# A change to a kernel

A Trainium2 kernel in raw Bass for eight cores. Each change is traced through the code before it is run; then its result is given, and at the end why.

## The reference

~~~python
import jax, jax.numpy as jnp
from jax import lax
D_MODEL = 1024
BATCH = 4
SEQ = 8192
DEPTH = 2
CHUNK = 64
EXPAND = 2
E_A = EXPAND * D_MODEL // 2
E_B = EXPAND * D_MODEL // 2
A_GROUPS = 8
A_BLOCK = 128
B_GROUPS = 8
CONV_WIDTH = 31
PLE_DIM = 256
NORM_EPS = 1e-6
LN_EPS = 1e-5
N_IN = 3 * E_A + 3 * E_B + 2 * D_MODEL
SPLIT_IDX = [E_A, 2 * E_A, 3 * E_A, 3 * E_A + E_B, 3 * E_A + 2 * E_B,
             3 * E_A + 3 * E_B, 3 * E_A + 3 * E_B + D_MODEL]
def _rmsnorm(x, g):
    xf = x.astype(jnp.float32)
    y = xf * lax.rsqrt(jnp.mean(xf * xf, axis=-1, keepdims=True) + NORM_EPS)
    return (y * g.astype(jnp.float32)).astype(x.dtype)
def _normalize(x):
    xf = x.astype(jnp.float32)
    mu = jnp.mean(xf, axis=-1, keepdims=True)
    var = jnp.mean(jnp.square(xf - mu), axis=-1, keepdims=True)
    return (xf - mu) * lax.rsqrt(var + LN_EPS)
def _chunk_causal_mask():
    c = jnp.arange(A_BLOCK) // CHUNK
    return c[:, None] >= c[None, :]
def _spatial_gating_branch(u, v, z, ln_g, ln_b, ws, bs):
    b_, s_, _ = v.shape
    v = (_normalize(v) * ln_g.astype(jnp.float32) + ln_b.astype(jnp.float32)).astype(u.dtype)
    ws = jnp.where(_chunk_causal_mask()[None], ws, jnp.zeros_like(ws))
    vb = v.reshape(b_, s_ // A_BLOCK, A_BLOCK, A_GROUPS, E_A // A_GROUPS)
    mixed = jnp.einsum('gij,bnjgc->bnigc', ws, vb) + bs.T[:, :, None]
    mixed = mixed.reshape(b_, s_, E_A)
    return u * mixed * jax.nn.silu(z)
def _conformer_conv_branch(a, a_gate, z, conv_w, conv_b, gn_g, gn_b):
    h = a * jax.nn.sigmoid(a_gate)
    h = lax.conv_general_dilated(
        h, conv_w[:, None, :].astype(h.dtype), window_strides=(1,),
        padding=[(CONV_WIDTH - 1, 0)], dimension_numbers=('NWC', 'WIO', 'NWC'),
        feature_group_count=E_B) + conv_b
    b_, s_, _ = h.shape
    hn = _normalize(h.reshape(b_, s_, B_GROUPS, E_B // B_GROUPS)).reshape(b_, s_, E_B)
    hn = (hn * gn_g.astype(jnp.float32) + gn_b.astype(jnp.float32)).astype(a.dtype)
    return jax.nn.silu(hn) * jax.nn.silu(z)
def setup_inputs(seed: int = 0) -> dict:
    key = jax.random.key(seed)
    ks = jax.random.split(key, 20)
    f32 = jnp.float32
    nrm = lambda k, shape, scale: jax.random.normal(k, shape, f32) * scale
    return {
        "x": nrm(ks[0], (BATCH, SEQ, D_MODEL), 1.0),
        "p": nrm(ks[1], (DEPTH, BATCH, SEQ, PLE_DIM), 1.0),
        "norm_g": 1.0 + nrm(ks[2], (DEPTH, D_MODEL), 0.05),
        "w_in": nrm(ks[3], (DEPTH, D_MODEL, N_IN), D_MODEL ** -0.5),
        "b_in": nrm(ks[4], (DEPTH, N_IN), 0.02),
        "a_ln_g": 1.0 + nrm(ks[5], (DEPTH, E_A), 0.05),
        "a_ln_b": nrm(ks[6], (DEPTH, E_A), 0.02),
        "a_ws": nrm(ks[7], (DEPTH, A_GROUPS, A_BLOCK, A_BLOCK), A_BLOCK ** -0.5),
        "a_bs": 1.0 + nrm(ks[8], (DEPTH, A_GROUPS, A_BLOCK), 0.1),
        "b_conv_w": nrm(ks[9], (DEPTH, CONV_WIDTH, E_B), CONV_WIDTH ** -0.5),
        "b_conv_b": nrm(ks[10], (DEPTH, E_B), 0.02),
        "b_gn_g": 1.0 + nrm(ks[11], (DEPTH, E_B), 0.05),
        "b_gn_b": nrm(ks[12], (DEPTH, E_B), 0.02),
        "w_pa": nrm(ks[13], (DEPTH, E_A, D_MODEL), E_A ** -0.5),
        "w_pb": nrm(ks[14], (DEPTH, E_B, D_MODEL), E_B ** -0.5),
        "w_out": nrm(ks[15], (DEPTH, D_MODEL, D_MODEL), D_MODEL ** -0.5),
        "ple_norm_g": 1.0 + nrm(ks[16], (DEPTH, D_MODEL), 0.05),
        "w_ple_gate": nrm(ks[17], (DEPTH, D_MODEL, D_MODEL), D_MODEL ** -0.5),
        "w_ple": nrm(ks[18], (DEPTH, PLE_DIM, D_MODEL), PLE_DIM ** -0.5),
        "final_g": 1.0 + nrm(ks[19], (D_MODEL,), 0.05),
    }
def reference(x, p, norm_g, w_in, b_in, a_ln_g, a_ln_b, a_ws, a_bs, b_conv_w, b_conv_b,
              b_gn_g, b_gn_b, w_pa, w_pb, w_out, ple_norm_g, w_ple_gate, w_ple, final_g):
    for i in range(DEPTH):
        h = _rmsnorm(x, norm_g[i])
        proj = jnp.einsum('bsd,dn->bsn', h, w_in[i]) + b_in[i]
        u, v, za, ab, ab_gate, zb, g_a, g_b = jnp.split(proj, SPLIT_IDX, axis=-1)
        y_a = _spatial_gating_branch(jax.nn.gelu(u), jax.nn.gelu(v), za,
                                     a_ln_g[i], a_ln_b[i], a_ws[i], a_bs[i])
        y_b = _conformer_conv_branch(ab, ab_gate, zb, b_conv_w[i], b_conv_b[i],
                                     b_gn_g[i], b_gn_b[i])
        merged = (jax.nn.sigmoid(g_a) * jnp.einsum('bse,ed->bsd', y_a, w_pa[i])
                  + jax.nn.sigmoid(g_b) * jnp.einsum('bse,ed->bsd', y_b, w_pb[i]))
        x = x + jnp.einsum('bsd,de->bse', merged, w_out[i])
        ple_gate = jax.nn.sigmoid(jnp.einsum('bsd,de->bse', _rmsnorm(x, ple_norm_g[i]), w_ple_gate[i]))
        x = x + ple_gate * jnp.einsum('bsk,kd->bsd', p[i], w_ple[i])
    return _rmsnorm(x, final_g)
~~~

## The kernel

This version passes the check below. Parts that the changes do not touch are left out, as marked.

~~~python
import numpy as np
from contextlib import ExitStack
import concourse.bass as bass
import concourse.mybir as mybir
from concourse.bass_utils import run_bass_kernel_spmd
F32 = mybir.dt.float32
BF16 = mybir.dt.bfloat16
AF = mybir.ActivationFunctionType
ALU = mybir.AluOpType
NCORES = 8
D = 1024
T = 512
PRE = 128
HW = 32
# ... lines 15 to 23 left out
NSB = NBL + 2
NL = 2
WIN_OFF = dict(u=0, v=1024, za=2048, ab=3072, gt=4096, zb=5120, ga=6144, gb=7168)
BCH = {k: v // 128 for k, v in WIN_OFF.items()}
# ... lines 28 to 31 left out
C_CB = 176
C_GNG = 192
C_GNB = 208
# ... lines 35 to 39 left out
class Ring:
# ... lines 41 to 45 left out
    def take(self):
        s = self.slots[self.i % len(self.slots)]
        self.i += 1
        self.uses[s] += 1
        return s, self.uses[s] - 1
class Norm:
    def __init__(self, idx, bk, src, nt, gcol, dst):
        self.idx, self.bk, self.src, self.nt, self.gcol, self.dst = idx, bk, src, nt, gcol, dst
# ... lines 54 to 56 left out
        self.bk = {}
        self.w = {}
class Pass:
    def __init__(self, f, l, nt, tile, last):
        self.f, self.l, self.nt, self.tile, self.last = f, l, nt, tile, last
        self.xb = f % 2
        self.nb = nt // 128
        self.xl, self.pl = 16 * (f // 2 + f % 2), 16 * (f // 2 + 1)
        self.bk = {}
# ... lines 66 to 68 left out
        self.halo = self.own_halo = self.halo_norm = None
        self.head = self.tail = 0
class Plan:
    def __init__(self, ntile):
        self.banks = Ring(8)
# ... lines 74 to 97 left out
        first.halo = first.own_halo = Halo(0, self.norm(('xh', 0), HW, C_NG, 'Bhh'))
# ... lines 99 to 102 left out
    def norm(self, src, nt, gcol, dst):
        n = Norm(self.norms, self.banks.take(), src, nt, gcol, dst)
        self.norms += 1
        return n
    def norm1(self, p):
        p.n1 = self.norm(('x', p.xb), p.nt, C_NG + p.l * 8, ('Bh', p.xb))
    def final(self, p):
        p.nf = self.norm(('x', p.xb), p.nt, C_FG, ('x', p.xb))
    def group(self, p, name, c, *wkey):
        p.bk[name, c] = self.banks.take()
        if wkey:
            self.used(p.w[wkey], p.bk[name, c])
    def used(self, w, bk):
        w['last'] = bk
    def load(self, p, *key):
        s, use = self.slots.take()
# ... lines 119 to 124 left out
        p.w[key] = dict(key=key, p=p, slot=s, use=use, first=first, at=16 * (self.casts if first else self.loads)[s],
                        last=None)
        self.wseq.append(p.w[key])
    def half(self, p, name, hh):
        self.load(p, name, hh)
        for m in range(4):
            self.group(p, name, hh * 4 + m, name, hh)
    def glu_half(self, p, hh):
        for name in ('gt', 'ab'):
            self.half(p, name, hh)
            if p.own_halo:
                for m in range(4):
                    p.own_halo.bk[name, hh * 4 + m] = self.banks.take()
                    self.used(p.w[name, hh], p.own_halo.bk[name, hh * 4 + m])
    def tail(self, p):
        self.half(p, 'pg', 0)
        self.load(p, 'ple')
        for c in range(4):
            self.group(p, 'ple', c, 'ple')
        self.half(p, 'pg', 1)
        for c in range(4, 8):
            self.group(p, 'ple', c, 'ple')
    def layer(self, p):
        q = p.prev
        p.vb0 = self.vblocks
        self.vblocks += p.nb
        self.half(p, 'u', 0)
        if q:
            self.n2(q)
        self.half(p, 'u', 1)
        self.half(p, 'za', 0)
        if q:
            self.tail(q)
        else:
            self.setup = [self.banks.take() for i in range(4)]
        self.half(p, 'za', 1)
        for hh in range(2):
            self.load(p, 'v', hh)
            for b in range(p.nb):
                self.group(p, 'v', (hh, b), 'v', hh)
            if hh == 0 and q and q.l == 1:
                self.final(q)
            if hh == 0 and q and q.tile is None:
                self.halo_of_1 = Halo(1, self.norm(('x', q.xb, q.nt - HW), HW, C_NG + 8, 'Bhh'))
# ... lines 169 to 177 stand in the diff
                self.half(p.halo, 'gt', hh)
                self.half(p.halo, 'ab', hh)
        for hh in range(2):
            self.load(p, 'cw', hh)
            self.banks.among(range(4))
            for c in range(4 * hh, 4 * hh + 4):
                self.group(p, 'cv', c, 'cw', hh)
            self.banks.among(range(4, 8))
            for name in (('ga', 0), ('pa', 0), 'var', ('ga', 1)) if hh == 0 else (('pa', 1), ('gb', 0), 'var', ('gb', 1)):
                if name == 'var':
                    for c in range(4 * hh, 4 * hh + 4):
                        self.group(p, 'var', c)
                    if hh == 0 and p.next:
                        self.norm1(p.next)
                else:
                    self.half(p, *name)
        self.banks.among(range(8))
        for name in ('pb', 'out'):
            for hh in range(2):
                self.half(p, name, hh)
        if not p.next:
            self.n2(p)
    def n2(self, p):
        p.n2 = self.norm(('x', p.xb), p.nt, C_PLEG + p.l * 8, ('Bh', p.xb))
def build_program(ntile):
# ... lines 203 to 222 left out
    def sb(name, shape, dt):
        return es.enter_context(nc.sbuf_tensor(name, shape, dt))
    def sem(name):
        return es.enter_context(nc.semaphore(name))
    xT = [sb("xT0", [128, 8, T], F32), sb("xT1", [128, 8, T], F32)]
    Bh = [sb("Bh0", [128, 8, T], BF16), sb("Bh1", [128, 8, T], BF16)]
    Bu = sb("Bu", [128, 8, T], BF16)
    Bv = sb("Bv", [128, 8, T], BF16)
    By = sb("By", [128, 8, T], BF16)
    F16 = sb("F16", [128, 8, T], F32)
    wring = sb("wring", [128, NS, 4096], BF16)
    sig = sb("sig", [128, 8, T], F32)
    tmp = sb("tmp", [128, 2, T], F32)
    sdev = sb("sdev", [128, 4, T], F32)
    rstd = sb("rstd", [128, 2, T], F32)
    br = sb("br", [128, 8, T], BF16)
    hglu = sb("hglu", [128, 8, HW + T], BF16)
    tails = sb("tails", [128, 2, 8, HW], BF16)
    xh = sb("xh", [128, 8, HW], F32)
    Bhh = sb("Bhh", [128, 8, HW], BF16)
    sigh = sb("sigh", [128, 8, HW], F32)
    hsh = sb("hsh", [128, 4, 4, HW + T], BF16)
    pbf = sb("pbf", [128, 2, 2, T], BF16)
    consts = sb("consts_sb", [128, NCOL], F32)
    wsTbf = sb("wsTbf", [128, 1024], BF16)
    Ct = sb("Ct", [128, 1024], F32)
    bv2 = sb("bv2", [128, 1024], BF16)
    Eb = sb("Eb", [128, 128], BF16)
    mask = sb("mask_sb", [128, 32], F32)
    ones_bf = sb("ones_bf", [128, 128], BF16)
# ... lines 253 to 258 stand in the diff
    banks = [es.enter_context(nc.psum_tensor("ps%d" % i, [128, 512], F32)) for i in range(8)]
    filled = [sem("filled%d" % i) for i in range(8)]
    done = [sem("done%d" % i) for i in range(8)]
    wload = [sem("wload%d" % s) for s in range(NS)]
# ... lines 263 to 271 left out
    setup_dve = sem("setup_dve")
# ... lines 273 to 276 left out
    normed = sem("normed")
    za_done = sem("za_done")
    vstat = sem("vstat")
    bstat = sem("bstat")
    vsqrt = sem("vsqrt")
    vscale = sem("vscale")
# ... lines 283 to 308 left out
    Bh1flat = Bh[1][:].rearrange("p a t -> p (a t)")
    ws1, bv1 = Bh1flat[:, 0:1024], Bh1flat[:, 1024:2048]
    ct1 = sdev[:].rearrange("p a t -> p (a t)")[:, 0:1024]
    hsh_flat = hsh[:].rearrange("p a b t -> p (a b t)")
    cw_stage = [hsh_flat[:, 0:4096], hsh_flat[:, 4096:8192]]
    gv = F16[:].rearrange("p (b h) t -> p b (h t)", h=2)
# ... lines 315 to 321 stand in the diff
        t0 = n.src[2] if len(n.src) > 2 else 0
        return xT[n.src[1]][:, kc, t0:t0 + n.nt]
    def norm_out(n, kc):
        if n.dst == 'Bhh':
            return Bhh[:, kc, :]
        return (Bh if n.dst[0] == 'Bh' else xT)[n.dst[1]][:, kc, :n.nt]
# ... lines 328 to 334 left out
    for w in plan.wseq:
        if w['first']:
            back_at[widx(w)] = (w['slot'], w['at'])
# ... lines 338 to 341 left out
    for w in plan.wseq:
        w['after'] = holder[w['slot']]
        holder[w['slot']] = w
    def wview(s, nk=8):
        if nk == 8:
            return wring[:, s, :].rearrange("p (k n) -> p k n", k=8)
        return wring[:, s, 0:2048].rearrange("p (k n) -> p k n", k=2)
    def loaded(h, w):
        h.wait_ge((wcast if w['first'] else wload)[w['slot']], w['at'])
    def tensor_program(h):
        def group(bk, wv, m, rhs, nt, nk=8):
            b, k = bk
            if k:
                h.wait_ge(done[b], k)
            for kc in range(nk):
                ins = h.matmul(banks[b][:, :nt], lhsT=wv[:, kc, m * 128:(m + 1) * 128], rhs=rhs[:, kc, :nt],
                               start=(kc == 0), stop=(kc == nk - 1))
            ins.then_inc(filled[b])
        def halfblock(p, name, hh, rhs, nt):
            w = p.w[name, hh]
            loaded(h, w)
            for m in range(4):
                group(p.bk[name, hh * 4 + m], wview(w['slot']), m, rhs, nt)
        def halfblock_by_k(p, name, rhs, ready, base):
            w = p.w[name, 0]
            loaded(h, w)
            wv = wview(w['slot'])
# ... lines 369 to 380 left out
        def norm(n):
# ... lines 382 to 384 left out
            for kc in range(8):
                h.wait_ge(squares, 8 * n.idx + kc + 1)
# ... lines 387 to 389 left out
        def setup():
            h.wait_ge(setup_dve, SETUP_ALL)
            for i, (b, k) in enumerate(plan.setup):
                l, hh = divmod(i, 2)
                if k:
                    h.wait_ge(done[b], k)
                h.matmul(banks[b][:, :], lhsT=ones_bf[:], rhs=(ws1 if l else wsTbf)[:, hh * 512:(hh + 1) * 512],
                         start=True, stop=True).then_inc(filled[b])
        def glu_half(p, hh):
            for name in ('gt', 'ab'):
                halfblock(p, name, hh, Bh[p.xb], p.nt)
                if p.own_halo:
                    if name == 'gt' and hh == 0:
                        h.wait_ge(normed, 8 * p.own_halo.n.idx + 8)
                    for m in range(4):
                        group(p.own_halo.bk[name, hh * 4 + m], wview(p.w[name, hh]['slot']), m, Bhh, HW)
        def values(p, hh):
            w = p.w['v', hh]
            loaded(h, w)
            wv = wview(w['slot'])
            for blk in range(p.nb):
                b, k = p.bk['v', (hh, blk)]
                if k:
                    h.wait_ge(done[b], k)
                for kc in range(8):
                    h.matmul(banks[b][:, :], lhsT=Bh[p.xb][:, kc, blk * 128:(blk + 1) * 128], rhs=wv[:, kc, :],
# ... lines 416 to 424 stand in the diff
                for blk in range(p.nb):
                    ins = h.matmul(banks[b][:, blk * 128:(blk + 1) * 128], lhsT=vhat[:, blk, g * 128:(g + 1) * 128],
                                   rhs=wsTbf[:, g * 128:(g + 1) * 128], start=True, stop=True)
                ins.then_inc(filled[b])
        def conv_half(p, hh):
# ... lines 430 to 433 left out
            for q in range(4):
# ... lines 435 to 437 left out
                for j in range(8):
                    for g in range(4):
                        o = q * 1024 + j * 128 + g * 32
                        ins = h.matmul(banks[b][32 * g:32 * g + 32, :nt], lhsT=wring[:, w['slot'], o:o + 32],
                                       rhs=hsh[:, q, g, HW - 4 * j:HW - 4 * j + nt], start=(j == 0), stop=(j == 7),
# ... lines 443 to 458 left out
        def tail(p):
            halfblock_by_k(p, 'pg', Bh[p.xb], normed, 8 * p.n2.idx)
            w = p.w['ple',]
            loaded(h, w)
            h.wait_ge(pload[p.xb], p.pl)
            for c in range(4):
                group(p.bk['ple', c], wview(w['slot'], 2), c, pbf[:, p.xb], p.nt, 2)
            halfblock(p, 'pg', 1, Bh[p.xb], p.nt)
            for c in range(4, 8):
                group(p.bk['ple', c], wview(w['slot'], 2), c, pbf[:, p.xb], p.nt, 2)
        def layer(p):
            q, hb = p.prev, Bh[p.xb]
            h.wait_ge(normed, 8 * p.n1.idx + 8)
            halfblock(p, 'u', 0, hb, p.nt)
            if q:
                norm(q.n2)
            halfblock(p, 'u', 1, hb, p.nt)
            halfblock(p, 'za', 0, hb, p.nt)
# ... lines 477 to 480 left out
            halfblock(p, 'za', 1, hb, p.nt)
            if q and q.l < p.l:
                h.wait_ge(swapped, 16 * 3)
            values(p, 0)
            if q and q.nf:
                norm(q.nf)
            if p.halo_norm:
                norm(p.halo_norm.n)
# ... lines 489 to 496 stand in the diff
                for hh in range(2):
                    halfblock(p.halo, 'gt', hh, Bhh, HW)
                    halfblock(p.halo, 'ab', hh, Bhh, HW)
            conv_half(p, 0)
            halfblock(p, 'ga', 0, hb, p.nt)
            centre_half(p, 0)
            h.wait_ge(mix_done, 8 * p.f + 8)
            halfblock(p, 'pa', 0, Bu, p.nt)
# ... lines 505 to 507 left out
            halfblock(p, 'ga', 1, hb, p.nt)
            conv_half(p, 1)
            halfblock(p, 'pa', 1, Bu, p.nt)
            centre_half(p, 1)
            halfblock(p, 'gb', 0, hb, p.nt)
            variance_half(p, 1)
            halfblock(p, 'gb', 1, hb, p.nt)
            halfblock_by_k(p, 'pb', By, cy, 8 * p.f)
            halfblock(p, 'pb', 1, By, p.nt)
            halfblock_by_k(p, 'out', Bu, merged, 8 * p.f)
            halfblock(p, 'out', 1, Bu, p.nt)
        h.wait_ge(setup_dve, SETUP_SMALL)
        norm(passes[0].n1)
        norm(passes[0].halo.n)
        for p in passes:
            layer(p)
        norm(p.n2)
# ... lines 525 to 530 stand in the diff
            r = n.idx % 2
            h.wait_ge(filled[b], k + 1)
            if n.idx >= 2:
                h.wait_ge(normed, 8 * (n.idx - 1))
            h.activation(out=rstd[:, r, :nt], in_=banks[b][:, :nt], func=AF.Ln, bias=eps[:, 0:1],
# ... lines 536 to 540 left out
        def squares_loaded(p):
            if p.f:
                h.wait_ge(xload[p.xb], p.xl)
# ... lines 544 to 556 left out
        def glu_half(p, hh):
            for m in range(4):
                c = hh * 4 + m
                b, k = p.bk['gt', c]
                h.wait_ge(filled[b], k + 1)
                if p.prev:
                    h.wait_ge(x_done, 8 * p.prev.f + c + 1)
                h.activation(out=sig[:, c, :p.nt], in_=banks[b][:, :p.nt], func=AF.Sigmoid,
                             bias=bcol(p.l, BCH['gt'] + c)).then_inc(done[b])
            if p.own_halo:
                halo_half(p.own_halo, hh)
        def halo_half(o, hh):
            for c in range(4 * hh, 4 * hh + 4):
                b, k = o.bk['gt', c]
                h.wait_ge(filled[b], k + 1)
                h.activation(out=sigh[:, c, :], in_=banks[b][:, :HW], func=AF.Sigmoid,
                             bias=bcol(o.l, BCH['gt'] + c)).then_inc(done[b])
        def gate_half(p, name, hh):
            prior = dict(ga='ab', gb='pa')[name]
            for c in range(4 * hh, 4 * hh + 4):
# ... lines 577 to 580 left out
                h.activation(out=sig[:, c, :p.nt], in_=banks[b][:, :p.nt], func=AF.Sigmoid,
                             bias=bcol(p.l, BCH[name] + c)).then_inc(done[b])
        def conv_copy_half(p, hh):
            for c in range(4 * hh, 4 * hh + 4):
# ... lines 585 to 590 left out
                h.activation(out=br[:, c % 4, :p.nt], in_=banks[b][:, :p.nt], func=AF.Identity,
                             bias=ccol(C_CB, p.l, c)).then_inc(cev)
        def conv_square_half(p, hh):
            for c in range(4 * hh, 4 * hh + 4):
                b, k = p.bk['cv', c]
                h.wait_ge(centred, 8 * p.f + c + 1)
                h.activation(out=br[:, 4 + c % 4, :p.nt], in_=banks[b][:, :p.nt], func=AF.Square,
# ... lines 598 to 603 stand in the diff
                h.activation(out=sdev[:, c % 4, :nt], in_=banks[b][:, :nt], func=AF.Ln,
                             bias=eps[:, 1:2]).then_inc(done[b])
                h.wait_ge(done[b], k + 1)
                h.activation(out=sdev[:, c % 4, :nt], in_=sdev[:, c % 4, :nt], func=AF.Exp,
                             scale=-0.5).then_inc(cexp)
        def conv_silu_half(p, hh):
            for c in range(4 * hh, 4 * hh + 4):
                b, k = p.bk['cv', c]
                h.wait_ge(done[b], k + 1)
                h.activation(out=br[:, c % 4, :p.nt], in_=sdev[:, c % 4, :p.nt], func=AF.Silu,
                             bias=ccol(C_GNB, p.l, c), scale=ccol(C_GNG, p.l, c)).then_inc(csilu)
        def u_half(p, hh):
            for c in range(4 * hh, 4 * hh + 4):
                b, k = p.bk['u', c]
                h.wait_ge(filled[b], k + 1)
                h.activation(out=Bu[:, c, :p.nt], in_=banks[b][:, :p.nt], func=AF.Gelu_apprx_tanh,
                             bias=bcol(p.l, BCH['u'] + c)).then_inc(done[b])
        def za_half(p, hh):
            for c in range(4 * hh, 4 * hh + 4):
# ... lines 623 to 628 left out
                h.activation(out=br[:, c % 4, :p.nt], in_=banks[b][:, :p.nt], func=AF.Silu,
                             bias=bcol(p.l, BCH['za'] + c)).then_inc(done[b])
# ... lines 631 to 636 left out
                h.activation(out=sig[:, c, :p.nt], in_=banks[b][:, :p.nt], func=AF.Sigmoid).then_inc(done[b])
        def v_half(p, hh):
            for blk in range(p.nb):
                b, k = p.bk['v', (hh, blk)]
                h.wait_ge(filled[b], k + 1)
                h.activation(out=gv[:, blk, hh * 512:(hh + 1) * 512], in_=banks[b][:, :],
                             func=AF.Gelu_apprx_tanh).then_inc(done[b])
        def v_normalize(p):
            for blk in range(p.nb):
                h.wait_ge(bstat, p.vb0 + blk + 1)
                h.activation(out=bsd[:, blk, 0:1], in_=bmv[:, blk, 1:2], func=AF.Sqrt,
                             bias=eps[:, 1:2]).then_inc(vsqrt)
                h.wait_ge(vscale, 2 * (p.vb0 + blk + 1))
                h.activation(out=vhat[:, blk, :], in_=gv[:, blk, :], func=AF.Identity,
                             bias=bsd[:, blk, 1:2], scale=bsd[:, blk, 0:1]).then_inc(vhat_done)
        def layer(p):
            q = p.prev
            u_half(p, 0)
            if q:
                rsqrt(q.n2)
            u_half(p, 1)
# ... lines 658 to 663 left out
            if p.halo_norm:
                squares_result(p.halo_norm.n, q)
            v_half(p, 0)
            if q and q.nf:
                rsqrt(q.nf)
# ... lines 669 to 676 stand in the diff
                h.wait_ge(filled[b], k + 1)
                h.activation(out=Bv[:, c, :p.nt], in_=banks[b][:, :p.nt], func=AF.Silu,
                             bias=bcol(p.l, BCH['zb'] + c)).then_inc(done[b])
            if p.halo and not p.own_halo:
                halo_half(p.halo, 0)
# ... lines 682 to 688 left out
            conv_square_half(p, 0)
            conv_rsqrt_half(p, 0)
            if p.next:
                rsqrt(p.next.n1)
# ... lines 693 to 700 stand in the diff
            squares_out(p)
        h.wait_ge(setup_dve, SETUP_SMALL)
        squares_loaded(passes[0])
        rsqrt(passes[0].n1)
# ... lines 705 to 715 left out
    def vector_program(h):
        def norm(n):
            r = n.idx % 2
            h.wait_ge(lnexp, n.idx + 1)
            for kc in range(8):
                h.scalar_tensor_tensor(
                    out=norm_out(n, kc), in0=norm_in(n, kc), scalar=consts[:, n.gcol + kc:n.gcol + kc + 1],
                    in1=rstd[:, r, :n.nt], op0=ALU.mult, op1=ALU.mult).then_inc(normed)
        def glu_half(p, hh):
            if p.tile is not None:
                head_copy(p, hh)
            if p.f:
                h.wait_ge(copies[hh], HALF_COPIES * p.f)
            for c in range(4 * hh, 4 * hh + 4):
                b, k = p.bk['ab', c]
                bg, kg = p.bk['gt', c]
                h.wait_ge(filled[b], k + 1)
                h.wait_ge(done[bg], kg + 1)
                h.scalar_tensor_tensor(
                    out=hglu[:, c, HW:HW + p.nt], in0=banks[b][:, :p.nt], scalar=bcol(p.l, BCH['ab'] + c),
                    in1=sig[:, c, :p.nt], op0=ALU.add, op1=ALU.mult).then_inc(done[b])
        def halo_half(o, hh):
            for c in range(4 * hh, 4 * hh + 4):
                b, k = o.bk['ab', c]
                bg, kg = o.bk['gt', c]
                h.wait_ge(filled[b], k + 1)
                h.wait_ge(done[bg], kg + 1)
                h.scalar_tensor_tensor(
                    out=tails[:, o.l, c, :], in0=banks[b][:, :HW], scalar=bcol(o.l, BCH['ab'] + c),
                    in1=sigh[:, c, :], op0=ALU.add, op1=ALU.mult).then_inc(done[b])
        def head_copy(p, hh):
# ... lines 747 to 749 left out
            if p.tile == 0:
                o = p.own_halo or plan.halo_of_1
                for c in range(4 * hh, 4 * hh + 4):
                    b, k = o.bk['ab', c]
                    h.wait_ge(done[b], k + 1)
                h.tensor_scalar(out=hglu[:, cs, 0:HW], in0=tails[:, p.l, cs, :],
                                scalar1=consts[:, C_FLAG:C_FLAG + 1], scalar2=None, op0=ALU.mult).then_inc(heads)
            else:
                h.wait_ge(tailed, p.tails_before)
                h.tensor_copy(out=hglu[:, cs, 0:HW], in_=tails[:, p.l, cs, :]).then_inc(heads)
        def tail_copy(p):
            for c in range(8):
                b, k = p.bk['ab', c]
                h.wait_ge(done[b], k + 1)
            h.wait_ge(heads, p.head + 2)
            h.tensor_copy(out=tails[:, p.l], in_=hglu[:, :, T:T + HW]).then_inc(tailed)
        def conv_half(p, hh):
            nt = p.nt
            for c in range(4 * hh, 4 * hh + 4):
                b, k = p.bk['cv', c]
                h.wait_ge(cexp, 8 * p.f + c + 1)
                h.scalar_tensor_tensor(
                    out=sdev[:, c % 4, :nt], in0=banks[b][:, :nt], scalar=ccol(C_CB, p.l, c),
                    in1=sdev[:, c % 4, :nt], op0=ALU.add, op1=ALU.mult).then_inc(done[b])
        def conv_out_half(p, hh):
# ... lines 775 to 778 left out
            for c in range(4 * hh, 4 * hh + 4):
                h.wait_ge(csilu, 8 * p.f + c + 1)
                h.tensor_tensor(out=By[:, c, :nt], in0=br[:, c % 4, :nt], in1=Bv[:, c, :nt],
                                op=ALU.mult).then_inc(cy)
        def gated_half(p, hh):
            nt = p.nt
            for c in range(4 * hh, 4 * hh + 4):
# ... lines 786 to 789 left out
                h.tensor_tensor(out=F16[:, c, :nt], in0=banks[b][:, :nt], in1=sig[:, c, :nt],
                                op=ALU.mult).then_inc(done[b])
        def za_half(p, hh):
            for c in range(4 * hh, 4 * hh + 4):
                b, k = p.bk['za', c]
                h.wait_ge(done[b], k + 1)
                h.tensor_tensor(out=Bu[:, c, :p.nt], in0=Bu[:, c, :p.nt], in1=br[:, c % 4, :p.nt],
                                op=ALU.mult).then_inc(za_done)
        def v_statistics(p):
            for blk in range(p.nb):
                for a in range(2):
                    b, k = p.bk['v', (a, blk)]
                    h.wait_ge(done[b], k + 1)
                    h.bn_stats(out=bst[:, blk, a, :], in_=gv[:, blk, a * 512:(a + 1) * 512]).then_inc(vstat)
                h.wait_ge(vstat, 2 * (p.vb0 + blk + 1))
                h.bn_aggr(out=bmv[:, blk, :], in_=bst[:, blk, :, :].rearrange("p a n -> p (a n)")).then_inc(bstat)
                h.wait_ge(vsqrt, p.vb0 + blk + 1)
                h.reciprocal(out=bsd[:, blk, 0:1], in_=bsd[:, blk, 0:1]).then_inc(vscale)
                h.wait_ge(vscale, 2 * (p.vb0 + blk) + 1)
                h.scalar_tensor_tensor(out=bsd[:, blk, 1:2], in0=bmv[:, blk, 0:1], scalar=-1.0,
                                       in1=bsd[:, blk, 0:1], op0=ALU.mult, op1=ALU.mult).then_inc(vscale)
        def mixed(p):
            h.wait_ge(za_done, 8 * p.f + 8)
            if p.l:
                h.wait_ge(swapped, 16 * 3)
            for g in range(8):
                b, k = p.bk['mix', g]
                h.wait_ge(filled[b], k + 1)
                h.scalar_tensor_tensor(
                    out=tmp[:, g % 2, :p.nt].rearrange("p (b i) -> p b i", i=128),
                    in0=banks[b][:, :p.nt].rearrange("p (b i) -> p b i", i=128),
                    scalar=ccol(C_LNG, p.l, g),
                    in1=Ct[:, g * 128:(g + 1) * 128].unsqueeze(1).broadcast_to([128, p.nb, 128]),
                    op0=ALU.mult, op1=ALU.add).then_inc(done[b])
                h.wait_ge(done[b], k + 1)
                h.tensor_tensor(out=Bu[:, g, :p.nt], in0=tmp[:, g % 2, :p.nt], in1=Bu[:, g, :p.nt],
                                op=ALU.mult).then_inc(mix_done)
        def ple_add(p):
            for c in range(8):
# ... lines 829 to 832 left out
                h.tensor_tensor(out=tmp[:, c % 2, :p.nt], in0=banks[b][:, :p.nt], in1=sig[:, c, :p.nt],
                                op=ALU.mult).then_inc(done[b])
                h.wait_ge(done[b], k + 1)
                h.tensor_tensor(out=xT[p.xb][:, c, :p.nt], in0=xT[p.xb][:, c, :p.nt], in1=tmp[:, c % 2, :p.nt],
                                op=ALU.add).then_inc(x_done)
        def layer(p):
# ... lines 839 to 849 left out
            if p.halo_norm:
                norm(p.halo_norm.n)
            v_statistics(p)
            if not q:
                h.wait_ge(cw_stored, 16 * 2)
                build_conv(1)
            for hh in range(2):
                if p.own_halo:
                    halo_glu_first(p, hh)
                else:
                    glu_half(p, hh)
            if p.tile is not None and not p.last:
                tail_copy(p)
            mixed(p)
            if p.halo and not p.own_halo:
                halo_half(p.halo, 0)
                halo_half(p.halo, 1)
            gated_half(p, 0)
            conv_half(p, 0)
            if p.next:
                norm(p.next.n1)
# ... lines 871 to 874 left out
            for c in range(8):
# ... lines 876 to 879 left out
                h.tensor_tensor(out=tmp[:, c % 2, :nt], in0=banks[b][:, :nt], in1=sig[:, c, :nt],
                                op=ALU.mult).then_inc(done[b])
# ... lines 882 to 884 left out
            for c in range(8):
                b, k = p.bk['out', c]
                h.wait_ge(filled[b], k + 1)
                h.tensor_tensor(out=xT[p.xb][:, c, :nt], in0=xT[p.xb][:, c, :nt], in1=banks[b][:, :nt],
                                op=ALU.add).then_inc(done[b])
        def halo_glu_first(p, hh):
            for c in range(4 * hh, 4 * hh + 4):
                b, k = p.bk['ab', c]
                bg, kg = p.bk['gt', c]
                h.wait_ge(filled[b], k + 1)
                h.wait_ge(done[bg], kg + 1)
                h.scalar_tensor_tensor(
                    out=hglu[:, c, HW:HW + p.nt], in0=banks[b][:, :p.nt], scalar=bcol(p.l, BCH['ab'] + c),
                    in1=sig[:, c, :p.nt], op0=ALU.add, op1=ALU.mult).then_inc(done[b])
            halo_half(p.own_halo, hh)
            head_copy(p, hh)
        def build_conv(l):
            for hh in range(2):
                o = C_CW + 256 * l + 128 * hh
                h.tensor_tensor(
# ... lines 905 to 907 left out
                    op=ALU.mult).then_inc(cw_built)
        def setup_sums():
            for i, (b, k) in enumerate(plan.setup):
                l, hh = divmod(i, 2)
                h.wait_ge(filled[b], k + 1)
                for gg in range(4):
                    g = hh * 4 + gg
                    c = (ct1 if l else Ct)[:, g * 128:(g + 1) * 128]
                    ins = h.scalar_tensor_tensor(out=c, in0=banks[b][:, gg * 128:(gg + 1) * 128],
# ... lines 917 to 922 stand in the diff
        h.memset(nj128_bf[:], -1.0 / 128.0).then_inc(setup_dve)
        h.memset(bv_stage[0:33, :], 0.0).then_inc(setup_dve)
        h.memset(hglu[:].rearrange("p b c -> p (b c)"), 0.0).then_inc(setup_dve)
        h.wait_ge(const_dma, 16)
        norm(passes[0].n1)
        norm(passes[0].halo.n)
        h.wait_ge(setup_dma, SETUP_DMA)
# ... lines 930 to 951 stand in the diff
        for p in passes:
            layer(p)
        norm(p.n2)
        ple_add(p)
        norm(p.nf)
    def gpsimd_program(h):
        def convert(i):
            li, blk = divmod(conv_order[i], NSB)
            ncols = 2048 if LAYER_BLOCKS[blk] == 'ple' else 4096
            h.dma_start(out=wscr_d[conv_order[i], :, 0:ncols],
                        in_=wts_d[li * NBL + blk, :, 0:ncols]).then_inc(conv[i % NCONV], 16)
        def load_x(p):
# ... lines 964 to 968 left out
            h.dma_start(out=xT[p.xb][:, :, :p.nt], in_=src).then_inc(xload[p.xb], 16)
        def load_p(p):
            col0 = 0 if p.tile is None else PRE + p.tile * T
            h.dma_start(out=pbf[:, p.xb, :, :p.nt], in_=pT_d[p.l, :, :, col0:col0 + p.nt]).then_inc(pload[p.xb], 16)
        def events(p):
            if p.tile is None:
                h.wait_ge(normed, 8 * plan.halo_of_1.n.idx + 8)
            else:
                t0 = p.tile * T
                if p.l == 0:
                    h.wait_ge(x_done, 8 * p.f + 8)
                    h.dma_start(out=x1_d[:, :, t0:t0 + T], in_=xT[p.xb][:]).then_inc(stored, 16)
                else:
                    h.wait_ge(normed, 8 * p.nf.idx + 8)
                    h.dma_start(out=out_d[:, :, t0:t0 + T], in_=xT[p.xb][:]).then_inc(stored, 16)
# ... lines 984 to 991 left out
        def cast(w):
            if w['after']:
                b, k = w['after']['last']
                h.wait_ge(filled[b], k + 1)
                h.wait_ge(wback[w['slot']], w['at'] - 16)
            ncols = 2048 if w['key'][0] == 'ple' else 4096
            h.dma_start(out=wring[:, w['slot'], 0:ncols],
                        in_=wts_d[BIDX[''.join(str(k) for k in w['key'])], :, 0:ncols]).then_inc(wcast[w['slot']], 16)
# ... lines 1000 to 1031 left out
    def sync_program(h):
        first = passes[0]
        h.dma_start(out=xT[0][:], in_=xT_d[:, :, PRE:PRE + T]).then_inc(xfirst, 16)
        h.dma_start(out=consts[:], in_=consts_d).then_inc(const_dma, 16)
        h.dma_start(out=xh[:], in_=xT_d[:, :, PRE - HW:PRE]).then_inc(xhload, 16)
        h.dma_start(out=mask[:], in_=mask_d).then_inc(setup_dma, 16)
# ... lines 1038 to 1044 stand in the diff
            for hh in range(2):
                h.wait_ge(cw_built, 2 * l + hh + 1)
                h.dma_start(out=wscr_d[l * NSB + NBL + hh, :, :], in_=cw_stage[hh]).then_inc(cw_stored, 16)
        def set_aside():
            for b, k in plan.setup:
                h.wait_ge(done[b], k + 1)
            h.wait_ge(setup_dve, SETUP_ALL)
# ... lines 1052 to 1054 left out
        def copy_half(p, hh):
            b, k = p.bk['ab', 4 * hh + 3]
# ... lines 1057 to 1065 left out
            for g in range(4):
                for s in range(4):
                    h.dma_start(out=hsh[32 * s:32 * s + 32, :, g, 4:HW + p.nt],
                                in_=hglu[32 * g:32 * g + 32, 4 * hh:4 * hh + 4, 4 - s:HW + p.nt - s]
                                ).then_inc(copies[hh], 16)
        for i, w in enumerate(plan.wseq):
            s, idx, p = w['slot'], widx(w), w['p']
            if p is first and w['key'] == ('gt', 1):
# ... lines 1074 to 1078 left out
            if w['first']:
                h.wait_ge(wcast[s], w['at'])
                h.dma_start(out=wscr_d[idx, :, 0:ncols], in_=wring[:, s, 0:ncols]).then_inc(wback[s], 16)
            else:
                if w['key'][0] == 'cw':
                    h.wait_ge(cw_stored, 16 * 4)
                elif idx in back_at:
                    k, v = back_at[idx]
                    h.wait_ge(wback[k], v)
                else:
                    k, v = conv_at[idx]
# ... lines 1090 to 1095 left out
                h.dma_start(out=wring[:, s, 0:ncols], in_=wscr_d[idx, :, 0:ncols]).then_inc(wload[s], 16)
            if w['after'] and w['after']['p'] in passes:
                if w['after']['key'] == ('ab', 0):
                    copy_half(w['after']['p'], 0)
                elif w['after']['key'] == ('cw', 0):
# ... lines 1101 to 1119 stand in the diff
    return nc
def _wblock(w, c0):
    return np.ascontiguousarray(w[:, c0:c0 + 512].reshape(8, 128, 512).transpose(1, 0, 2)).reshape(128, 4096)
def _layer_blocks(inp, l):
    out = np.zeros((NBL, 128, 4096), np.float32)
# ... lines 1125 to 1129 left out
        base, hh = n[:-1], int(n[-1])
# ... lines 1131 to 1153 left out
    nt = a.shape[0]
# ... lines 1155 to 1160 left out
def _make_in_maps(layers, xs, inp):
    B, S, _ = xs.shape
    half = S // 2
# ... lines 1164 to 1171 left out
    for core in range(2 * B):
        b, hf = core // 2, core % 2
        s0 = hf * half
        xc = np.zeros((PRE + half, D), np.float32)
        xc[PRE:] = xs[b, s0:s0 + half]
        pc = np.zeros((len(layers), PRE + half, 256), np.float32)
        for li, l in enumerate(layers):
            pc[li, PRE:] = p[l, b, s0:s0 + half]
# ... lines 1180 to 1187 left out
def _gather(results, B, S):
    half = S // 2
    out = np.empty((B, S, D), np.float32)
    for core in range(2 * B):
        b, hf = core // 2, core % 2
        o = np.asarray(results[core]["outT"])
        out[b, hf * half:(hf + 1) * half] = o.transpose(2, 1, 0).reshape(half, D)
    return out
def _run(layers, xs, inp):
    B, S, _ = xs.shape
# ... lines 1198 to 1205 left out
~~~

## The check

Each version is built for the chip and then run in the instruction-level simulator with its race detector on. The run must end, and the outputs must be finite and agree with the reference within bounds. A version can fail by a data race, a semaphore race, a deadlock, NaN or inf, wrong values, a read of memory that it has not written, or a refusal by the build. The simulator fills memory that was never written with NaN and refuses most reads of bytes that still belong to an earlier tile.

## Change 1, to the kernel above

~~~diff
--- before.py
+++ after.py
@@ -169,9 +169,9 @@
                 p.halo_norm = p.next.halo = self.halo_of_1
         for hh in range(2):
             self.glu_half(p, hh)
-        for g in range(8):
-            self.group(p, 'mix', g)
         for hh in range(2):
+            for g in range(4 * hh, 4 * hh + 4):
+                self.group(p, 'mix', g)
             self.half(p, 'zb', hh)
         if p.halo and not p.own_halo:
             for hh in range(2):
@@ -253,6 +253,7 @@
     j128_bf = sb("j128_bf", [128, 128], BF16)
     nj128_bf = sb("nj128_bf", [128, 128], BF16)
     eps = sb("eps", [128, 2], F32)
+    dummy = sb("dmy_sb", [128, 2], F32)
     bst = sb("bst", [128, 4, 2, 6], F32)
     bmv = sb("bmv", [128, 4, 2], F32)
     bsd = sb("bsd", [128, 4, 2], F32)
@@ -315,7 +316,7 @@
     vhat = Bv[:].rearrange("p (b h) t -> p b (h t)", h=2)
     SETUP_DMA = 16 * 6
     HALF_COPIES = 16 * 16
-    SETUP_SMALL, SETUP_ALL = 5, 21
+    SETUP_SMALL, SETUP_ALL = 6, 22
     def norm_in(n, kc):
         if n.src[0] == 'xh':
             return xh[:, kc, :]
@@ -416,9 +417,9 @@
                              start=(kc == 0), stop=False)
                 h.matmul(banks[b][:, :], lhsT=Eb[:], rhs=bv2[:, hh * 512:hh * 512 + 512],
                          start=False, stop=True).then_inc(filled[b])
-        def mix(p):
+        def mix_half(p, hh):
             h.wait_ge(vhat_done, p.vb0 + p.nb)
-            for g in range(8):
+            for g in range(4 * hh, 4 * hh + 4):
                 b, k = p.bk['mix', g]
                 if k:
                     h.wait_ge(done[b], k)
@@ -489,8 +490,8 @@
             values(p, 1)
             glu_half(p, 0)
             glu_half(p, 1)
-            mix(p)
             for hh in range(2):
+                mix_half(p, hh)
                 halfblock(p, 'zb', hh, hb, p.nt)
             if p.halo and not p.own_halo:
                 h.wait_ge(normed, 8 * p.halo.n.idx + 8)
@@ -525,6 +526,8 @@
         tail(p)
         norm(p.nf)
     def scalar_program(h):
+        def ln_table():
+            h.activation(out=dummy[:, 1:2], in_=dummy[:, 0:1], func=AF.Ln)
         def rsqrt(n):
             nt = n.nt
             b, k = n.bk
@@ -598,6 +601,7 @@
                              bias=ccol(C_CB, p.l, c)).then_inc(csq)
         def conv_rsqrt_half(p, hh):
             nt = p.nt
+            ln_table()
             for c in range(4 * hh, 4 * hh + 4):
                 b, k = p.bk['var', c]
                 h.wait_ge(filled[b], k + 1)
@@ -669,8 +673,8 @@
             if p.halo_norm:
                 rsqrt(p.halo_norm.n)
             v_half(p, 1)
+            glu_half(p, 0)
             v_normalize(p)
-            glu_half(p, 0)
             glu_half(p, 1)
             for c in range(8):
                 b, k = p.bk['zb', c]
@@ -693,8 +697,8 @@
             gate_half(p, 'ga', 1)
             conv_silu_half(p, 0)
             conv_copy_half(p, 1)
+            conv_square_half(p, 1)
             gate_half(p, 'gb', 0)
-            conv_square_half(p, 1)
             conv_rsqrt_half(p, 1)
             gate_half(p, 'gb', 1)
             conv_silu_half(p, 1)
@@ -917,6 +921,7 @@
                                                  scalar=ccol(C_LNB, l, g), in1=c, op0=ALU.mult, op1=ALU.add)
                 ins.then_inc(done[b])
         h.memset(ones_bf[:], 1.0).then_inc(setup_dve)
+        h.memset(dummy[:], 1.0).then_inc(setup_dve)
         h.memset(eps[:, 0:1], 1e-6).then_inc(setup_dve)
         h.memset(eps[:, 1:2], 1e-5).then_inc(setup_dve)
         h.memset(j128_bf[:], 1.0 / 128.0).then_inc(setup_dve)
@@ -930,22 +935,22 @@
         build_conv(0)
         wst3 = wst_stage.rearrange("p (g i) -> p g i", i=128)
         h.memset(wst3[64:128, :, 0:64], 0.0).then_inc(setup_dve)
-        h.wait_ge(setup_dve, 8)
+        h.wait_ge(setup_dve, 9)
         h.tensor_copy(out=wsTbf[:], in_=wst_stage[:, 0:1024]).then_inc(setup_dve)
         h.tensor_copy(out=ws1, in_=wst_stage[:, 1024:2048]).then_inc(setup_dve)
         h.memset(Eb[:], 0.0).then_inc(setup_dve)
-        h.wait_ge(setup_dve, 11)
+        h.wait_ge(setup_dve, 12)
         h.memset(Eb[0:1, :], 1.0).then_inc(setup_dve)
         h.memset(Eb[32:33, :], 1.0).then_inc(setup_dve)
         for l, bv in enumerate((bv2[:], bv1)):
             h.memset(bv, 0.0).then_inc(setup_dve)
-        h.wait_ge(setup_dve, 15)
+        h.wait_ge(setup_dve, 16)
         for l, bv in enumerate((bv2[:], bv1)):
             h.tensor_copy(out=bv[0:33, :], in_=bv_stage[0:33, l * 1024:(l + 1) * 1024]).then_inc(setup_dve)
-        h.wait_ge(setup_dve, 17)
+        h.wait_ge(setup_dve, 18)
         for l, bv in enumerate((bv2[:], bv1)):
             h.tensor_copy(out=bv_hif[0:33, l * 1024:(l + 1) * 1024], in_=bv[0:33, :]).then_inc(setup_dve)
-        h.wait_ge(setup_dve, 19)
+        h.wait_ge(setup_dve, 20)
         for l, bv in enumerate((bv2[:], bv1)):
             h.tensor_tensor(out=bv[32:33, :], in0=bv_stage[32:33, l * 1024:(l + 1) * 1024],
                             in1=bv_hif[32:33, l * 1024:(l + 1) * 1024], op=ALU.subtract).then_inc(setup_dve)
@@ -1038,7 +1043,7 @@
         h.dma_start(out=wst_stage, in_=wsT_d).then_inc(setup_dma, 16)
         h.dma_start(out=Ct[:], in_=bsrep_d[:, 0:1024]).then_inc(setup_dma, 16)
         h.dma_start(out=ct1, in_=bsrep_d[:, 1024:2048]).then_inc(setup_dma, 16)
-        h.wait_ge(setup_dve, 6)
+        h.wait_ge(setup_dve, 7)
         h.dma_start(out=bv_stage[0:1, :], in_=bvrow_d).then_inc(setup_dma, 16)
         h.dma_start(out=bv_stage[32:33, :], in_=bvrow_d).then_inc(setup_dma, 16)
         def store_conv_weights(l):
@@ -1101,19 +1106,19 @@
                     copy_half(w['after']['p'], 1)
         h.wait_ge(aside, 16 * 3)
     with nc.Block() as block:
-        @block.tensor
+        block.tensor
         def _(h):
             tensor_program(h)
-        @block.scalar
+        block.scalar
         def _(h):
             scalar_program(h)
-        @block.vector
+        block.vector
         def _(h):
             vector_program(h)
-        @block.gpsimd
+        block.gpsimd
         def _(h):
             gpsimd_program(h)
-        @block.sync
+        block.sync
         def _(h):
             sync_program(h)
     es.close()
~~~

### Trace

1. The diff in order.
- Plan: banks are now taken as mix 0–3, zb 0–3, mix 4–7, zb 4–7.
- SBUF: new `dummy`, `[128, 2]` F32.
- `SETUP_SMALL, SETUP_ALL` go from 5, 21 to 6, 22.
- Tensor: `mix` becomes `mix_half(p, hh)`, placed before each zb half.
- Scalar: `ln_table()` is added and called at the head of `conv_rsqrt_half`. `glu_half(p, 0)` moves before `v_normalize`, and `conv_square_half(p, 1)` moves before `gate_half(p, 'gb', 0)`.
- Vector: one memset of `dummy`, with the later `setup_dve` thresholds raised by one.
- Sync: the threshold 6 becomes 7.
- Block: five lines such as `@block.tensor` become `block.tensor`.

2. Plan against tensor order. Suppose the ring over eight banks gives mix 0 bank r. Mix 0–3 take r..r+3, zb 0–3 take r+4..r+7, mix 4–7 take r..r+3 again with the next use index, and zb 4–7 take r+4..r+7. The tensor loop emits `mix_half(p, hh)` then `halfblock(p, 'zb', hh, ...)`, the same order. Mix 4 waits `done[b]` from mix 0, incremented by vector in `mixed`. Zb 4 waits `done[b]` from zb 0, incremented by scalar. Banks and use counts agree.

3. Setup counts. The increments are ones 1, dummy 2, eps 3 and 4, j128 5, nj128 6; so 6 covers the small constants. `bv_stage` is 7, matching the sync wait of 7. `hglu` is 8 and the `wst3` memset 9, matching the wait of 9. The two copies and `Eb` give 12; the two `Eb` rows and two bv memsets give 16; copies give 18, then 20; subtractions give 22. Every raised threshold matches its increment, and `SETUP_ALL` is 22.

4. `dummy`. Does `ln_table` read bytes that something wrote? `h.memset(dummy[:], 1.0)` writes both columns as increment 2, and the scalar program begins with `h.wait_ge(setup_dve, SETUP_SMALL)`, which is 6. Column 0 is never written again; column 1 is written only by scalar and not read. Ln of 1.0 is 0, finite. Both operands are SBUF F32, legal on ScalarE. `dummy` itself is 8 bytes per partition.

5. `glu_half(p, 0)` before `v_normalize`. Can it hang? Vector's `v_statistics` waits `vsqrt`, which scalar now reaches only after four gt activations, plus four halo ones in the pass with `own_halo`. Those need `filled` of gt banks, whose earlier occupants are v banks that scalar releases in `v_half`. Halo gt takes the other four banks, likewise released by `v_half`. No gt 0 activation needs a result of `v_statistics` by the printed lines. For later passes `x_done` of the previous pass is also needed; the position of `ple_add` within vector's `layer` is in left-out lines, so that wait is not settled here. Gt 1 on tensor later needs banks freed by vector's ab work, but scalar is past half 0 by then. No cycle shows in the printed lines.

6. `conv_square_half(p, 1)` before gb 0. It waits `centred`, produced on tensor by `centre_half(p, 1)`, which precedes `halfblock(p, 'gb', 0, ...)`. Its tensor predecessors are pa 1 and conv 1; `conv_copy_half(p, 1)` and `gate_half(p, 'ga', 1)` come earlier on scalar. Nothing ahead of the square needs gb 0 in the printed lines.

7. The split of mix around zb: does zb now write storage that mix still reads? `vhat = Bv[:].rearrange("p (b h) t -> p b (h t)", h=2)`, so `vhat[:, 0, 512:1024]` is `Bv[:, 1, :]`. Mix half 1 with g = 4 and blk = 0 reads `vhat[:, 0, 512:640]`, which is `Bv[:, 1, 0:128]`. The scalar zb loop writes `Bv[:, c, :p.nt]` after only `h.wait_ge(filled[b], k + 1)` on the zb bank.

For c = 1 that bank is filled by zb half 0, which tensor issues before `mix_half(p, 1)`. Formerly all eight mixes preceded zb, and TensorE matmuls complete in program order by the Trainium skill's tensor-engine page, so zb's fill covered the mixes. Now zb c = 1 and mix g = 4 have no wait between them. Mix g = 4 also waits for `done` of mix g = 0, so the write can come first. For c = 3 the same holds with block 1. If the engines' programs run, this is an unordered write against a read in SBUF, with wrong vhat values as its effect.

8. The last hunk. What do the five bare names do? In the version before the change, `@block.tensor` handed the following function to the block, which is how a program reached the engine. After the change, `block.tensor` is an expression whose value is dropped, and `def _(h): tensor_program(h)` only binds the name `_`. The next `def _(h)` rebinds it, through scalar, vector, gpsimd and sync. No printed line calls `_`, and `tensor_program`, `scalar_program`, `vector_program`, `gpsimd_program`, `sync_program` are called only inside it; the block exits, then come `es.close()` and `return nc`. So none of the five bodies is traced.

9. Consequence for steps 2 to 7. Every memset, matmul, activation, DMA, wait and increment in the printed kernel sits inside those bodies or, like the wait in `loaded`, is reached only from them. With none registered there is no wait to hang on and no pair of accesses to race, so the finding of step 7 is not reached. It would be the fault only if the bodies were run.

10. The output. `outT` is written only by `h.dma_start(out=out_d[:, :, t0:t0 + T], in_=xT[p.xb][:])` in `events`, called from `gpsimd_program`. That program is never entered, so no byte of `out_d` is written. Does anything fill it otherwise? The left-out setup lines declare tensors; what they do beyond that is not printed. The check fills memory never written with NaN, so `_gather` copies NaN into `out`. Whether the builder refuses a block with no instructions is not shown by the code, and the Trainium skill does not say.

11. Weighing. Two faults stand. The race over Bv between zb half 0 and mix half 1 is real in the text of the programs, but lies behind the decorators. The lost decorators are certain on every schedule and come first: the programs never reach an engine. The forecast is that the run ends at once with an output still NaN. Less likely alternatives are a refusal of the empty kernel by the build, or a report of the Bv race should the bodies run after all.

Verdict before the run: it produces NaN or inf (chance of passing: 2 in 100).

### Result

The version gave wrong values.

~~~text
output 0 (4, 8192, 1024): relative error 1.000e+00 (under 2e-2 is asked for); farthest at (1, 6969, 47): 0.0 for -6.089886665344238
~~~

## Trying a fix

Step 8 found it: with five bare `block.*` lines no program runs, so relative error 1.000e+00 and 0.0 against -6.089886665344238 are an untouched output. Restoring the decorators exposes step 7's race; `filled` of mix 7, awaited before zb 1 writes `Bv`, covers every mix read and keeps the split.

~~~diff
--- before.py
+++ after.py
@@ -678,4 +678,7 @@
             glu_half(p, 1)
             for c in range(8):
+                if c == 1:
+                    b, k = p.bk['mix', 7]
+                    h.wait_ge(filled[b], k + 1)
                 b, k = p.bk['zb', c]
                 h.wait_ge(filled[b], k + 1)
@@ -1107,17 +1110,17 @@
         h.wait_ge(aside, 16 * 3)
     with nc.Block() as block:
-        block.tensor
+        @block.tensor
         def _(h):
             tensor_program(h)
-        block.scalar
+        @block.scalar
         def _(h):
             scalar_program(h)
-        block.vector
+        @block.vector
         def _(h):
             vector_program(h)
-        block.gpsimd
+        @block.gpsimd
         def _(h):
             gpsimd_program(h)
-        block.sync
+        @block.sync
         def _(h):
             sync_program(h)
~~~

The decorators hand all five programs to their engines again. Mix half 1 needs only vector's release of mix 0 to 3, never a zb result, so the new wait closes no cycle; zb 0 overwrites only a row that mix half 0 read. The `dummy` writes are ordered by scalar's own later `done` waits, and the counts agree. The moved `glu_half` and `conv_square_half` calls rest partly on unprinted lines, which is the remaining risk. Chance of passing: 88 in 100.

The patched version passed the check.

The run confirms that the restored decorators bring back a correct output and that the added wait closes no cycle. No run had the decorators without the wait, so its need rests on the code; the patched version was not run on a chip. The patch cures both faults, giving up overlap of zb 1 to 3 with mix half 1. "Needs only vector's release" is too narrow: `mix_half` also waits for `vhat_done`.

## Why change 1 failed

A program reaches its engine through the decorator: `@block.tensor` hands the function below it to the block, while a bare `block.tensor` is an expression and `def _(h)` just binds a name. The five `@` signs protected the kernel before the change. That the output started at zero comes from the message; finite zeros fail on the bound, not on a NaN test, and the NaN fill that the check states did not show in this output.

The second fault was not shown by a run. Its rule is that a wait on a TensorE fill covers the matmuls issued before it, since they complete in program order by the Trainium skill's TensorE page. Before the change `mix(p)` ran all eight groups ahead of either zb half, so the zb fill that scalar waits for followed every read of `vhat`.

The lost decorators would stand on a chip too: a kernel that issues no store computes no result, whatever its buffer holds.

The trace in hindsight. Step 10 went wrong. It found that "no byte of `out_d` is written" but then carried the NaN fill over to the output tensor: "so `_gather` copies NaN into `out`". That the fill also covers an external output was assumed. The printed code shows the missing store, and `_gather` copies whatever `results[core]["outT"]` holds; neither settles its initial value. The bound test on finite zeros was another possible ending, and the trace did not weigh it. Step 11 repeated the mistake as "an output still NaN".

Steps 8 and 9 reached the real cause. The counts of step 3 (6, 9, 12, 16, 18, 20, 22) recount correctly. Step 5 is too broad where it calls the earlier occupants of the gt banks v banks: in a pass where `self.final(q)` takes a bank between the two v halves, one gt bank follows that norm's instead. Its sentence that gt 1 "needs banks freed by vector's ab work" holds only in the pass with `own_halo`; in the others gt 1 takes the banks of gt 0, which scalar frees. Neither had a part in the result.

Step 7's second fault stands in the code but was not run in the failing version, since no program was issued. The patched version does not have it: scalar waits for the fill of mix 7 before it writes `Bv` for c = 1, and the row it writes for c = 0 is read by mix half 0 alone, ahead of the zb fill.

To carry over. When a change touches the lines that hand programs to a block, check that each still carries its decorator. If none does, forecast from what the untouched output buffer holds, which in this check was zero, rather than from the NaN fill. Then trace the programs as if they ran, since a repair of the decorators exposes any race behind them.
